# A change to a kernel

A Trainium2 kernel in raw Bass. Each change is traced through the code before it is run; then its result is given, and at the end why.

## The inputs

From the reference program:

~~~python
D_MODEL = 1024
BATCH = 1
SEQ = 256
DEPTH = 1
CHUNK = 64
Q_BLOCK = 128
SB_HEAD_DIM = 64
SB_HEADS = D_MODEL // 128
SB_WIDTH = SB_HEADS * SB_HEAD_DIM
SSM_WIDTH = D_MODEL // 2
SSM_GROUP = 16
SSM_GROUPS = SSM_WIDTH // SSM_GROUP
SSM_STATE = 64
N_MEM = 256
XA_HEADS = 4
XA_HEAD_DIM = D_MODEL // XA_HEADS
D_FF = 11 * D_MODEL // 4
CONV_WIDTH = 3
RMS_EPS = 1e-6
IN_WIDTH = 3 * SB_WIDTH + SSM_WIDTH + 2 * D_MODEL
D_MIX = D_MODEL
D_MLSTM = D_MIX // 2
N_MLSTM_HEADS = 4
DH_MLSTM = D_MLSTM // N_MLSTM_HEADS
CONV_W = 4
D_GMLP = D_MIX - D_MLSTM
N_GMLP_GROUPS = 8
DG_GMLP = D_GMLP // N_GMLP_GROUPS
GMLP_BLOCK = 128
D_IN = 4 * D_MLSTM + 2 * N_MLSTM_HEADS + 2 * D_GMLP
N_EXPERT_GROUPS = 4
EXPERTS_PER_GROUP = 8
N_EXPERTS = N_EXPERT_GROUPS * EXPERTS_PER_GROUP
TOP_K = 2
D_FF_EXPERT = 512
MOE_BLOCK = 128
EPS = 1e-6
_drawn_inputs = setup_inputs
def setup_inputs(seed=0):
    out = dict(first_inputs(seed))
    for name, value in second_inputs(seed + 1).items():
        if name != "x":
            out[name + "_2"] = value
    return out
def setup_inputs(seed=0):
    import zlib
    import numpy as np
    out = dict(_drawn_inputs(seed))
    spreads = {}
    factors = {'b_gate': 7.304,
     'ssm_a_re': 8.0,
     'ssm_b_re': 3.189,
     'ssm_b_im': 3.04,
     'ssm_c_re': 2.862,
     'ssm_c_im': 2.847,
     'ssm_b_glu': 6.614,
     'ffn_conv_b': 4.994,
     'norm1_g_2': 3.528,
     'b_igate_2': 8.0,
     'g_mlstm_out_2': 4.148,
     'g_gmlp_v_2': 8.0,
     'b_spatial_2': 8.0,
     'g_gmlp_out_2': 6.251,
     'norm2_g_2': 4.044,
     'b_router_group_2': 8.0,
     'b_router_expert_2': 4.932,
     'final_g_2': 2.917}
    for name, (base, spread) in spreads.items():
        noise = np.random.default_rng([zlib.crc32(name.encode()), seed]).standard_normal(out[name].shape)
        drawn = base * np.exp(spread * noise) if base else spread * noise
        out[name] = __import__('jax').numpy.asarray(drawn.astype(out[name].dtype))
    for name, factor in factors.items():
        out[name] = (out[name] * factor).astype(out[name].dtype)
    return out
~~~

## The kernel

This version passes the check below. Parts that the changes do not touch are left out, as marked.

~~~python
from contextlib import ExitStack
import numpy as np
import concourse.bass as bass
from concourse import mybir
ALU = mybir.AluOpType
ACT = mybir.ActivationFunctionType
F32 = mybir.dt.float32
I32 = mybir.dt.int32
AX = mybir.AxisListType
P = 128
D = 1024
T = 256
KT = D // P
TT = T // P
RING = 12
UNIT = 8 * P
EPS = 1e-6
HEADS = 8
HD = 64
STILES = 16
XH = 4
FT = 22
MH = 4
GG = 8
NE = 32
EG = 8
NG = 4
CAP = 64
MAXR = T // CAP
PAIRS = NE // 2
FE = 512
TWO_PI_HI = 6.28125
TWO_PI_LO = 2 * np.pi - 6.28125
ROUND = 12582912.0
GELU_C = 0.044715
GELU_K = float(np.sqrt(2 / np.pi))
RSQRT_SEED = 0x5F3759DF
UNITS = []
UNITS += [("u", i) for i in range(4)] + [("q", i) for i in range(4)] + [("k", i) for i in range(4)]
UNITS += [("v", i) for i in range(4)] + [("xk", i) for i in range(8)] + [("xv", i) for i in range(8)]
# ... lines 41 to 51 left out
UNIT_AT = {key: n for n, key in enumerate(UNITS)}
DENSE = len(UNITS)
PER_EXPERT = 12
PAIR = 2 * PER_EXPERT
assert DENSE % RING == 0 and PAIR % RING == 0
COLS = {}
# ... lines 58 to 62 left out
NCOLS = sum(w for _, w in COLS.values())
NORMS = ["mix_pre", "mem", "mix_post", "xa_pre", "xa_post", "ffn_pre", "ffn_post", "norm1", "norm2", "final"]
class BankRing:
    def __init__(self, banks, plan, freed):
        self.banks, self.plan, self.freed = banks, plan, freed
        self.at = {key: n for n, (key, _) in enumerate(plan)}
    def bank(self, key):
        return self.banks[self.at[key] % len(self.banks)]
    def claim(self, pe, key):
        before = self.at[key] - len(self.banks)
        if before >= 0:
            reader = self.plan[before][1]
            pe.wait_ge(self.freed[reader], sum(r == reader for _, r in self.plan[:before + 1]))
    def read(self, key):
        reader = self.plan[self.at[key]][1]
        return self.freed[reader], sum(r == reader for _, r in self.plan[:self.at[key] + 1])
def program(nc, dram, out):
    with ExitStack() as ctx:
        def sb(name, shape, dt=F32):
            return ctx.enter_context(nc.sbuf_tensor(name, shape, dt))
        def sem(name):
            return ctx.enter_context(nc.semaphore(name))
# ... lines 85 to 87 left out
        sq = sb("sq", [P, KT, T])
        ident = sb("ident", [P, P])
        ones = sb("ones", [P, P])
        tri = sb("tri", [P, P])
        before = sb("before", [P, P])
# ... lines 93 to 97 left out
        cols = sb("cols", [P, NCOLS])
        hb = sb("hb", [P, 24])
        ms = sb("ms", [P, 24])
        ri = sb("ri", [P, 24], I32)
        rstd = sb("rstd", [P, 24])
        rt = sb("rt", [P, 24])
        rb = sb("rb", [P, T])
        arena = sb("arena", [P, 31136])
        bbd = sb("bbd", [P, 2, 4, P])
        def view(start, *shape, parts=P):
            n = int(np.prod(shape))
            v = arena[0:parts, start:start + n]
            if len(shape) == 1:
                return v
            names = "abcd"[:len(shape)]
            sizes = {names[i]: shape[i] for i in range(len(shape))}
            return v.rearrange(f"p ({' '.join(names)}) -> p {' '.join(names)}", **sizes)
# ... lines 115 to 132 left out
        ssm = view(30368, 24, STILES)
        merged = view(0, KT, T)
        mg = view(2048, 2, 512)
        xqT = view(3072, KT, T)
        prob = view(5120, 2, T)
        probT = view(5632, 2, TT, T)
        xoT = view(6656, KT, T)
        post = view(8704, 2, T)
        sm = view(9216, 4, 8)
        up = view(9472, 3, 2, T + 4)
        acc = view(11040, 3, 2, T)
# ... lines 144 to 164 left out
        ycat = view(17688, KT, T)
        w_if = view(19736, KT, 8)
        b_if = view(19800, 2, parts=MH)
        vsum = view(19804, 2)
# ... lines 169 to 178 left out
        first = view(2680, EG)
# ... lines 180 to 196 left out
        psum = [ctx.enter_context(nc.psum_tensor(f"psum{i}", [P, 512], F32)) for i in range(8)]
        STAT = psum[7]
        landed = [sem(f"landed{i}") for i in range(RING)]
        used = sem("used")
        s_x, s_mem, s_par = sem("x_in"), sem("mem_in"), sem("params_in")
        s_par2, s_par3 = sem("mixer2_params_in"), sem("router_params_in")
        s_out = sem("out_stored")
        consts = sem("consts_ready")
        squares, sums, scales, spread = sem("squares_ready"), sem("sums_ready"), sem("scales_ready"), sem("spread_ready")
        rb_ready = sem("spread_copied")
        h_ready, x_ready = sem("h_ready"), sem("x_ready")
        act_chain, dve_chain, pool_chain = sem("act_chain"), sem("dve_chain"), sem("pool_chain")
        p_freed = {"act": sem("pbank_freed_act"), "dve": sem("pbank_freed_dve")}
        x_freed = {"act": sem("xbank_freed_act"), "dve": sem("xbank_freed_dve")}
# ... lines 211 to 242 left out
        pplan = [(("u", i), "act") for i in range(2)] + [(("q", i), "act") for i in range(2)]
        pplan += [(("k", i), "act") for i in range(2)] + [(("v", i), "act") for i in range(2)]
        pplan += [(("xk", i), "act") for i in range(4)] + [(("xv", i), "act") for i in range(4)]
        pplan += [(("gate", i), "act") for i in range(8)] + [(("glu", i), "act") for i in range(2)]
        for i in range(4):
            pplan += [(("ba", i), "dve"), (("bs", i), "dve")]
        pplan += [(("out", i), "dve") for i in range(4)] + [(("xq", i), "act") for i in range(4)]
        pplan += [(("xav", i), "act") for i in range(XH)]
        pplan += [(("xo", i), "dve") for i in range(4)] + [(("dn", i), "dve") for i in range(4)]
        pplan += [(("v2", i), "act") for i in range(2)] + [(("qk2", i), "act") for i in range(4)]
        pplan += [(("vg", i), "act") for i in range(2)] + [(("ug", i), "act") for i in range(2)]
        pplan += [(("o2", i), "act") for i in range(2)] + [(("out2", i), "dve") for i in range(4)]
        pb = BankRing(psum[0:4], pplan, p_freed)
# ... lines 256 to 284 left out
        def col(name, i=0):
            start = COLS[name][0] + i
            return cols[:, start:start + 1]
        block = ctx.enter_context(nc.Block())
        @block.sync
        def _(sp):
            sp.dma_start(x[:], dram["xT"]).then_inc(s_x, 16)
            for n in range(RING):
                sp.dma_start(ring[:, n], dram["stream"][n]).then_inc(landed[n], 16)
            stream = dram["stream"]
            with sp.Fori(1, (DENSE + NE * PER_EXPERT) // RING) as i:
                for s in range(RING):
                    sp.wait_ge(used, RING * i + (s + 1 - RING))
                    sp.dma_start(ring[:, s], stream[bass.ds(RING * i + s, 1)].rearrange("a p n -> p (a n)")
                                 ).then_inc(landed[s], 16)
            sp.wait_ge(rounds_ready, 1)
            n_rounds = sp.value_load(rounds[0:1, 0:1], min_val=1, max_val=MAXR)
            with sp.If(n_rounds > 1):
                with sp.Fori(1, n_rounds) as r:
                    with sp.Fori(0, NE) as i:
                        for s in range(RING):
                            sp.wait_ge(used, r * (NE * PER_EXPERT) + RING * i + (DENSE + s + 1 - RING))
                            sp.dma_start(ring[:, s], stream[bass.ds(RING * i + (DENSE + s), 1)].rearrange(
                                "a p n -> p (a n)")).then_inc(landed[s], 16)
            sp.wait_ge(res_ready, KT)
            sp.dma_start(out, res).then_inc(s_out, 16)
            sp.wait_ge(s_out, 16)
        @block.gpsimd
        def _(pool):
            n = [0]
            def link(ins):
                n[0] += 1
                ins.then_inc(pool_chain, 1)
                pool.wait_ge(pool_chain, n[0])
            pool.dma_start(cols[:], dram["cols"]).then_inc(s_par, 16)
            pool.dma_start(ssm[:, 0:3], dram["ssm_a"]).then_inc(s_par, 16)
            pool.dma_start(mem, dram["memT"]).then_inc(s_mem, 16)
            link(pool.memset(ones[:], 1.0))
            link(pool.memset(mask_lt[:], 1.0))
            link(pool.memset(mask_le[:], 1.0))
            link(pool.memset(head_sel[:], 1.0))
            link(pool.memset(half_ones[:], 1.0))
            link(pool.affine_select(out=ident[:], in_=ones[:], compare_op=ALU.is_equal, fill=0.0, base=0,
                                    pattern=[[-1, P]], channel_multiplier=1))
            link(pool.affine_select(out=tri[:], in_=ones[:], compare_op=ALU.is_ge, fill=0.0, base=0,
                                    pattern=[[-1, P]], channel_multiplier=1))
            link(pool.affine_select(out=before[:], in_=ones[:], compare_op=ALU.is_gt, fill=0.0, base=0,
                                    pattern=[[1, P]], channel_multiplier=-1))
            for b in (0, 2):
                link(pool.affine_select(out=mask_lt[:, b], in_=mask_lt[:, b], compare_op=ALU.is_gt, fill=0.0,
                                        base=0, pattern=[[1, P]], channel_multiplier=-1))
                link(pool.affine_select(out=mask_le[:, b], in_=mask_le[:, b], compare_op=ALU.is_ge, fill=0.0,
                                        base=0, pattern=[[1, P]], channel_multiplier=-1))
            link(pool.affine_select(out=head_sel[:], in_=head_sel[:], compare_op=ALU.is_equal, fill=0.0, base=0,
                                    pattern=[[-1, MH], [0, P]], channel_multiplier=1))
            link(pool.affine_select(out=half_ones[:, 0:1], in_=half_ones[:, 0:1], compare_op=ALU.is_gt, fill=0.0,
                                    base=64, pattern=[[0, 1]], channel_multiplier=-1))
            link(pool.affine_select(out=half_ones[:, 1:2], in_=half_ones[:, 1:2], compare_op=ALU.is_ge, fill=0.0,
                                    base=-64, pattern=[[0, 1]], channel_multiplier=1))
            link(pool.memset(bbd[:], 0.0))
            link(pool.memset(cbd[:], 0.0))
            for g in range(8):
                for c in range(2):
                    pool.dma_start(bbd[16 * g:16 * g + 16, c, :, (g % 2) * 64:(g % 2) * 64 + 64],
                                   dram["ssm_b"][16 * g:16 * g + 16, c]).then_inc(s_par, 16)
            pool.dma_start(craw[:], dram["ssm_c"]).then_inc(s_par, 16)
            pool.iota(slots[:], pattern=[[1, CAP]], base=0, channel_multiplier=0,
                      allow_small_or_imprecise_dtypes=True).then_inc(consts, 1)
            pool.wait_ge(used, UNIT_AT["dn", FT - 1] + 1)
            pool.dma_start(mixw, dram["mixw"]).then_inc(s_par2, 16)
            for g in range(2):
                pool.dma_start(bsp[64 * g:64 * g + 64], bass.AP(
                    tensor=dram["bsp"].tensor, offset=g * P, ap=[[0, 64], [2 * P, 4], [1, P]])).then_inc(s_par2, 16)
            pool.dma_start(w_if, dram["w_if"]).then_inc(s_par2, 16)
            pool.dma_start(b_if, dram["b_if"]).then_inc(s_par2, 16)
            pool.wait_ge(used, UNIT_AT["out2", 7] + 1)
            pool.dma_start(w_r, dram["w_r"]).then_inc(s_par3, 16)
            pool.dma_start(b_r, bass.AP(tensor=dram["b_r"].tensor, offset=0, ap=[[0, P], [1, 36]])
                           ).then_inc(s_par3, 16)
        @block.scalar
        def _(act):
            n = [0]
            def link(ins):
                n[0] += 1
                ins.then_inc(act_chain, 1)
                act.wait_ge(act_chain, n[0])
            def square_input(norm, src):
                if norm:
                    act.wait_ge(sums, norm)
                for i in range(4):
                    act.activation(sq[:, 2 * i:2 * i + 2], src[:, 2 * i:2 * i + 2], ACT.Square).then_inc(squares, 1)
            def square_banks(norm, key, unit):
                act.wait_ge(sums, norm)
                for i in range(4):
                    act.wait_ge(used, UNIT_AT[unit(i)] + 1)
                    act.activation(sq[:, 2 * i:2 * i + 2].rearrange("p a t -> p (a t)"), pb.bank((key, i))[:],
                                   ACT.Square).then_inc(squares, 1)
            def copy_spread(norm):
                act.wait_ge(spread, norm + 1)
                act.copy(rb[:], STAT[:, T:2 * T]).then_inc(rb_ready, 1)
            def evict(key, unit, dst, scale=None):
                act.wait_ge(used, UNIT_AT[unit] + 1)
                if scale is None:
                    act.copy(dst, pb.bank(key)[:]).then_inc(p_freed["act"], 1)
                else:
                    act.mul(dst, pb.bank(key)[:], scale).then_inc(p_freed["act"], 1)
            def two(v, i):
                return v[:, 2 * i:2 * i + 2].rearrange("p a t -> p (a t)")
            act.wait_ge(s_x, 16)
            square_input(0, x)
            act.wait_ge(s_par, 16 * 19)
            act.activation(ssm[:, 3], ssm[:, 2], ACT.Exp).then_inc(ssm_trig, 1)
            act.wait_ge(ssm_args, 1)
            act.activation(ssm[:, 6], ssm[:, 4], ACT.Exp).then_inc(ssm_trig, 1)
            act.wait_ge(ssm_args, 2)
            act.activation(ssm[:, 10], ssm[:, 8], ACT.Sin).then_inc(ssm_trig, 1)
            act.activation(ssm[:, 11], ssm[:, 9], ACT.Sin).then_inc(ssm_trig, 1)
            act.wait_ge(s_mem, 16)
# ... lines 403 to 454 left out
            for i in range(2):
# ... lines 456 to 458 left out
                for c in range(2):
                    ins = act.activation(gt[:, 2 * i + c], pb.bank(("glu", i))[:, c * T:c * T + T], ACT.Tanh,
                                         bias=hb[:, 16 + 2 * i + c:17 + 2 * i + c], scale=0.5)
                ins.then_inc(p_freed["act"], 1)
            square_banks(2, "out", lambda i: ("out", 2 * i + 1))
            copy_spread(2)
            act.wait_ge(x_ready, 4)
            square_input(3, x)
            for i in range(4):
                evict(("xq", i), ("xq", 2 * i + 1), two(xqT, i), (D // XH) ** -0.5)
            for i in range(8 + 1):
# ... lines 470 to 475 left out
                if i:
# ... lines 477 to 480 left out
                    act.copy(probT[:, hh % 2, :, tt * P:tt * P + P],
                             xb.bank(("pt", i - 1))[:, 0:T].rearrange("p (m t) -> p m t", m=TT)
                             ).then_inc(x_freed["act"], 1)
                    if tt:
                        act.wait_ge(xo_done, hh + 1)
                        act.copy(two(xoT, hh), pb.bank(("xav", hh))[:]).then_inc(p_freed["act"], 1)
            square_banks(4, "xo", lambda i: ("xo", 2 * i + 1))
            copy_spread(4)
            act.wait_ge(x_ready, 8)
            square_input(5, x)
            for j in range(FT):
                b = j % 3
                act.wait_ge(used, UNIT_AT[("fv", j)] + 1)
# ... lines 494 to 501 left out
                act.wait_ge(conv_g, j + 1)
                act.activation(fs[:, b, 0], acc[:, b, 0], ACT.Square).then_inc(gelu_sq, 1)
                act.wait_ge(gelu_in, j + 2)
                act.activation(fs[:, b, 0], fs[:, b, 0], ACT.Tanh, scale=GELU_K * GELU_C).then_inc(gelu_th, 1)
            square_banks(6, "dn", lambda i: ("dn", FT - 1))
            copy_spread(6)
            act.wait_ge(x_ready, 12)
            square_input(7, x)
            act.wait_ge(if_ready, 1)
            link(act.activation(ifr[:, 2], ifr[:, 1], ACT.Abs))
            link(act.activation(ifr[:, 2], ifr[:, 2], ACT.Exp, scale=-1.0))
# ... lines 513 to 531 left out
            def gelu2(g, key, unit, keep, scratch):
                act.wait_ge(used, UNIT_AT[unit] + 1)
                act.copy(keep, pb.bank(key)[:])
                act.activation(scratch, pb.bank(key)[:], ACT.Square).then_inc(p_freed["act"], 1)
                act.wait_ge(gelu_in, g + 1)
                act.activation(scratch, scratch, ACT.Tanh, scale=GELU_K * GELU_C).then_inc(gelu_th, 1)
# ... lines 538 to 553 left out
            act.wait_ge(hm_ready, MH)
            act.activation(sq[:, 0:4], hm, ACT.Square).then_inc(hsq, 1)
            act.wait_ge(gm_ready, 1)
            act.activation(sq[:, 4:8], gm, ACT.Square).then_inc(hsq, 1)
            act.wait_ge(hsum, 1)
            act.wait_ge(x_ready, 16)
            square_input(8, x)
            for i in range(4):
                act.wait_ge(tr_done, i + 1)
                act.copy(xtok[:, i // 2, (i % 2) * 512:(i % 2) * 512 + 512], xb.bank(("tr", i))[:]
                         ).then_inc(x_freed["act"], 1)
            for tt in range(TT):
                act.wait_ge(rt_max, tt + 1)
# ... lines 567 to 576 left out
            with act.Fori(0, n_pairs) as it:
# ... lines 578 to 580 left out
                act.wait_ge(gath_done, 2 * it + 3)
                act.copy(xg0, psum[6][:]).then_inc(xg_low, 1)
                act.wait_ge(hT_done, it + 1)
                act.copy(hT.rearrange("p f c -> p (f c)"), psum[4][:]).then_inc(hT_ready, 1)
                act.wait_ge(used, it * PAIR + (DENSE + PAIR))
                act.copy(yg[:, 0:512], psum[6][:]).then_inc(yg_low, 1)
            act.wait_ge(x_ready, 20)
            square_input(9, x)
        @block.vector
        def _(dve):
            n = [0]
            def link(ins):
                n[0] += 1
                ins.then_inc(dve_chain, 1)
                dve.wait_ge(dve_chain, n[0])
            def two(v, i):
                return v[:, 2 * i:2 * i + 2].rearrange("p a t -> p (a t)")
            def ts(o, a, s1, op0, s2=None, op1=None):
                if op1 is None:
                    return dve.tensor_scalar(o, a, s1, None, op0)
                return dve.tensor_scalar(o, a, s1, s2, op0, op1)
            def tt_(o, a, b, op):
                return dve.tensor_tensor(o, a, b, op)
            def stt(o, a, s1, b, op0, op1):
                return dve.scalar_tensor_tensor(out=o, in0=a, scalar=s1, in1=b, op0=op0, op1=op1)
            def rsqrt(w):
                a, y, t = ms[:, 0:w], rstd[:, 0:w], rt[:, 0:w]
                link(ts(ri[:, 0:w], a.bitcast(I32), 1, ALU.logical_shift_right))
                link(ts(y.bitcast(I32), ri[:, 0:w], -1, ALU.mult, RSQRT_SEED, ALU.add))
                for step in range(4):
                    link(tt_(t, y, y, ALU.mult))
                    link(tt_(t, t, a, ALU.mult))
                    link(ts(t, t, -0.5, ALU.mult, 1.5, ALU.add))
                    if step < 3:
                        link(tt_(y, y, t, ALU.mult))
                return tt_(y, y, t, ALU.mult)
            def norm_scale(norm):
                dve.wait_ge(sums, norm + 1)
                link(ts(ms[:, 0:TT], STAT[:, 0:TT], 1.0 / D, ALU.mult, EPS, ALU.add))
                rsqrt(TT).then_inc(scales, 1)
            def normed(norm, src, dst, done):
                dve.wait_ge(spread, norm + 1)
                for k in range(KT):
                    stt(dst[:, k], src[:, k], col(NORMS[norm], k), STAT[:, T:2 * T], ALU.mult, ALU.mult
                        ).then_inc(done, 1)
            def add_normed(norm, key, copied):
                dve.wait_ge(rb_ready, copied)
                for i in range(4):
                    bank = pb.bank((key, i))
                    if i:
                        dve.wait_ge(x_ready, done_x[0])
                    for c in range(2):
                        ins = stt(post[:, c], bank[:, c * T:c * T + T], col(NORMS[norm], 2 * i + c), rb[:],
                                  ALU.mult, ALU.mult)
                    ins.then_inc(p_freed["dve"], 1)
                    dve.wait_ge(*pb.read((key, i)))
                    tt_(x[:, 2 * i:2 * i + 2], x[:, 2 * i:2 * i + 2], post, ALU.add).then_inc(x_ready, 1)
                    done_x[0] += 1
            done_x = [0]
            norm_scale(0)
            dve.wait_ge(s_par, 16 * 19)
            normed(0, x, h, h_ready)
            ts(hb[:, 0:16], cols[:, COLS["b_gate"][0]:COLS["b_gate"][0] + 16], 0.5, ALU.mult)
            ts(hb[:, 16:20], cols[:, COLS["b_glu"][0]:COLS["b_glu"][0] + 4], 0.5, ALU.mult).then_inc(dve_halves, 1)
            are, aim, dt, adt, th = ssm[:, 0], ssm[:, 1], ssm[:, 3], ssm[:, 4], ssm[:, 5]
            rad, turns, ang, cang, sin, cos = ssm[:, 6], ssm[:, 7], ssm[:, 8], ssm[:, 9], ssm[:, 10], ssm[:, 11]
# ... lines 647 to 697 left out
                    tt_(powers[:, (k + 1) % 2, 0], ptmp[:, 0], ptmp[:, 1], ALU.subtract)
                    link(ts(powers[:, (k + 1) % 2, 1], ptmp[:, 2], 2.0, ALU.mult))
                k, w = k + 1, 2 * w
            fr, fi = (v.unsqueeze(2).to_broadcast([P, STILES, 16]) for v in (fre, fim))
            a3 = ta[:, 0:256].rearrange("p (j t) -> p j t", j=STILES)
            b3 = tb[:, 0:256].rearrange("p (j t) -> p j t", j=STILES)
            tt_(a3, craw[:, 0], fr, ALU.mult)
# ... lines 705 to 714 left out
            def turned(j, which):
                return rot[:, which, j].unsqueeze(1).to_broadcast([P, 2, T])
# ... lines 717 to 735 left out
            def y_out(i):
                dve.wait_ge(y_done, 4 * i + 4)
                stt(yT[:, i], uT[:, i], col("d", i), STAT[:, 0:T], ALU.mult, ALU.add).then_inc(y_freed, 1)
# ... lines 739 to 773 left out
            for i in range(4):
                for c, key in enumerate(("ba", "bs")):
                    dve.wait_ge(used, UNIT_AT[(key, i)] + 1)
                    if i and c == 0:
                        dve.wait_ge(merged_ready, i)
                    tt_(mg[:, c], two(gates, 4 * c + i), pb.bank((key, i))[:], ALU.mult).then_inc(p_freed["dve"], 1)
                    dve.wait_ge(*pb.read((key, i)))
                tt_(two(merged, i), mg[:, 0], mg[:, 1], ALU.add).then_inc(merged_ready, 1)
            norm_scale(2)
            add_normed(2, "out", 1)
            norm_scale(3)
            normed(3, x, h, h_ready)
            for i in range(8 + 1):
# ... lines 787 to 793 left out
                    ts(prob[:, (i - 1) % 2], prob[:, (i - 1) % 2], sm[:, 3, i - 1:i], ALU.mult
                       ).then_inc(prob_ready, 1)
            norm_scale(4)
            add_normed(4, "xo", 2)
            norm_scale(5)
            normed(5, x, h, h_ready)
            link(dve.memset(up[:, :, :, 0:4], 0.0))
            for j in range(FT):
# ... lines 802 to 815 left out
                if j >= 3:
                    dve.wait_ge(used, UNIT_AT[("dn", j - 3)] + 1)
                stt(hid[:, b], fs[:, b, 1], 0.5, acc[:, b, 1], ALU.mult, ALU.mult).then_inc(hid_ready, 1)
            norm_scale(6)
            add_normed(6, "dn", 3)
            norm_scale(7)
            normed(7, x, h, h_ready)
            dve.wait_ge(s_par2, 16 * 5)
# ... lines 824 to 852 left out
            def gelu2(g, keep, scratch):
                stt(scratch, scratch, 1.0 / GELU_C, keep, ALU.add, ALU.mult).then_inc(gelu_in, 1)
                dve.wait_ge(gelu_th, g + 1)
                link(ts(scratch, scratch, 0.5, ALU.mult, 0.5, ALU.add))
                return tt_(keep, keep, scratch, ALU.mult)
            for tt in range(TT):
                dve.wait_ge(*pb.read(("vg", tt)))
                gelu2(FT + 1 + tt, gv[:, tt], gvs[:, tt]).then_inc(vb_ready, 1)
            for tt in range(TT):
                dve.wait_ge(vsq, tt + 1)
            link(ts(ms[:, 0:TT], vsum, 1.0 / 512, ALU.mult, EPS, ALU.add))
            link(rsqrt(TT))
            for tt in range(TT):
                ts(gv[:, tt], gv[:, tt], rstd[:, tt:tt + 1], ALU.mult).then_inc(vb_ready, 1)
# ... lines 867 to 901 left out
            tt_(gm, gm, ug, ALU.mult).then_inc(gm_ready, 1)
            dve.wait_ge(hsum, 1)
            bank = xb.bank(("hsum", 0))
            ts(ms[:, 0:8], bank[:, 0:8], 1.0 / P, ALU.mult, EPS, ALU.add)
            ts(ms[:, 8:24], bank[:, 8:24], 1.0 / 64, ALU.mult, EPS, ALU.add).then_inc(x_freed["dve"], 1)
            dve.wait_ge(*xb.read(("hsum", 0)))
            rsqrt(24).then_inc(hscale, 1)
            for i in range(4):
# ... lines 910 to 939 left out
            def pick(values, w, where, best, tmp):
                link(dve.tensor_reduce(best, values, AX.X, ALU.max))
                link(ts(where, values, best, ALU.is_equal))
                link(tt_(where, where, first[:, 0:w], ALU.mult))
                link(dve.tensor_reduce(tmp, where, AX.X, ALU.max))
                link(ts(where, where, tmp, ALU.is_equal))
# ... lines 946 to 995 left out
            def gather_matrix(first_column):
                for e in range(2):
                    for tt in range(TT):
                        ins = ts(gat[:, tt, CAP * e:CAP * e + CAP], slots[:],
                                 rank[:, tt, bass.ds(first_column + e, 1)], ALU.is_equal)
                ins.then_inc(g_ready, 1)
# ... lines 1002 to 1031 left out
        def _(pe):
            def unit(key):
                k = UNIT_AT[key]
                pe.wait_ge(landed[k % RING], 16 * (k // RING + 1))
                return ring[:, k % RING]
            def mm(o, a, b, start, stop):
                return pe.matmul(o, a, b, start=start, stop=stop, skip_group_check=True)
            def norm_sums(norm):
                for k in range(KT):
                    if k % 2 == 0:
                        pe.wait_ge(squares, 4 * norm + k // 2 + 1)
                    for tt in range(TT):
                        ins = mm(STAT[:, tt:tt + 1], sq[:, k, tt * P:tt * P + P], ones[:, 0:1],
                                 k == 0 and tt == 0, k == KT - 1)
                ins.then_inc(sums, 1)
                pe.wait_ge(scales, norm + 1)
                for tt in range(TT):
                    ins = mm(STAT[:, T + tt * P:T + tt * P + P], rstd[:, tt:tt + 1].to_broadcast([P, P]), ident[:],
                             True, True)
                ins.then_inc(spread, 1)
            def cols_pair(bank, key, i, src, ready, base):
                for c in range(2):
                    w = unit((key, 2 * i + c))
                    for k in range(KT):
                        if ready is not None and i == 0 and c == 0:
                            pe.wait_ge(ready, base + k + 1)
                        ins = mm(bank[:, c * T:c * T + T], w[:, k * P:k * P + P], src[:, k], k == 0, k == KT - 1)
                    ins.then_inc(used, 1)
            def rows_part(banks, key, first_unit, n_units, src, total, k0):
                for u in range(n_units):
                    w = unit((key, first_unit + u))
                    for kk in range(2):
                        k = k0 + 2 * u + kk
                        for tt in range(TT):
                            ins = mm(banks[tt][:], src[:, k, tt * P:tt * P + P], w[:, kk * 512:kk * 512 + 512],
                                     k == 0, k == total - 1)
                    ins.then_inc(used, 1)
            def pairs(key, n, src, ready=None, base=0):
                for i in range(n):
                    pb.claim(pe, (key, i))
                    cols_pair(pb.bank((key, i)), key, i, src, ready, base)
            pe.wait_ge(consts, 1)
            norm_sums(0)
            pairs("u", 2, h, h_ready, 0)
            norm_sums(1)
# ... lines 1077 to 1095 left out
            def inputs_of(j):
                i, q = j // 4, j % 4
                if j == 0:
                    pe.wait_ge(s_par, 16 * 19)
                    pe.wait_ge(*pb.read(("u", 1)))
                xb.claim(pe, ("bu", j))
                for c in range(2):
                    ins = mm(xb.bank(("bu", j))[:, c * T:c * T + T], bbd[32 * q:32 * q + 32, c, i],
                             uT[32 * q:32 * q + 32, i], True, True)
                ins.then_inc(bu_done, 1)
            def outputs_of(j):
                i, q = j // 4, j % 4
                pe.wait_ge(st_ready, j + 1)
                if q == 0 and i:
                    pe.wait_ge(y_freed, i)
                for c in range(2):
                    ins = mm(STAT[32 * q:32 * q + 32, 0:T], cbd[:, c, j], st[:, j % 2, c], c == 0, c == 1)
                ins.then_inc(y_done, 1)
# ... lines 1114 to 1147 left out
            def half_depth(bank, key, i, src):
                w = unit((key, i))
                for c in range(2):
                    for k in range(4):
                        ins = mm(bank[:, c * T:c * T + T], w[:, (4 * c + k) * P:(4 * c + k + 1) * P], src[:, k],
                                 k == 0, k == 3)
                ins.then_inc(used, 1)
# ... lines 1155 to 1164 left out
                pb.claim(pe, ("bs", i))
                half_depth(pb.bank(("bs", i)), "bs", i, gt)
            pe.wait_ge(merged_ready, 4)
            pairs("out", 4, merged)
            norm_sums(2)
            norm_sums(3)
            pairs("xq", 4, h, h_ready, 16)
            pe.wait_ge(*pb.read(("xq", 3)))
            for i in range(8 + 1):
                if i < 8:
# ... lines 1175 to 1195 left out
                                         m == 0, m == 1)
                        ins.then_inc(xo_done, 1)
            pe.wait_ge(*pb.read(("xav", XH - 1)))
            pairs("xo", 4, xoT)
            norm_sums(4)
            norm_sums(5)
            for i in range(4):
                pb.claim(pe, ("dn", i))
# ... lines 1204 to 1306 left out
                                     True, True)
                ins.then_inc(hspread, 1)
            pe.wait_ge(*xb.read(("hspread", 3)))
            pairs("out2", 4, ycat)
            norm_sums(8)
            pe.wait_ge(h_ready, 48)
            for i in range(4):
                xb.claim(pe, ("tr", i))
# ... lines 1315 to 1341 left out
            def gather():
                for k in range(KT):
                    c = (k % 4) * 2 * CAP
                    for tt in range(TT):
                        ins = mm(psum[6 + k // 4][:, c:c + 2 * CAP], xtok[:, tt, k * P:k * P + P], gat[:, tt],
                                 tt == 0, tt == 1)
                    if k % 4 == 3:
                        ins.then_inc(gath_done, 1)
            def scatter():
                for k in range(KT):
                    ins = mm(psum[k // 2][:, (k % 2) * T:(k % 2) * T + T], yg[:, k * P:k * P + P], scwT, False, True)
                return ins
            def pair_unit(it, n):
                pe.wait_ge(landed[n % RING], it * (16 * PAIR // RING) + 16 * ((DENSE + n) // RING + 1))
                return ring[:, n % RING]
# ... lines 1357 to 1401 left out
def tiles_of(w):
    k, n = w.shape
    return w.reshape(k // P, P, n // P, P).transpose(2, 1, 0, 3).reshape(n // P, P, k)
def half_tiles_of(w):
    t = tiles_of(w)
    return t.reshape(-1, 2, P, 512).transpose(0, 2, 1, 3).reshape(-1, P, UNIT)
def row_tiles_of(w):
    k, n = w.shape
    return w.reshape(k // 256, 2, P, n // 512, 512).transpose(3, 0, 2, 1, 4).reshape(-1, P, UNIT)
# ... lines 1411 to 1416 left out
        "xo": tiles_of(a["xa_wo"][0]), "glu": half_tiles_of(a["ssm_w_glu"][0]),
# ... lines 1418 to 1424 left out
    for n, (key, i) in enumerate(UNITS):
# ... lines 1426 to 1431 left out
    def column(v):
        return v.reshape(-1, P).T
# ... lines 1434 to 1443 left out
    def states(v):
        return v.reshape(STILES, P).T
# ... lines 1446 to 1464 left out
def kernel(**inputs):
    import concourse.bacc as bacc
    from concourse.bass_utils import run_bass_kernel_spmd
    laid = {k: np.ascontiguousarray(v) for k, v in lay_out({k: np.asarray(v) for k, v in inputs.items()}).items()}
    nc = bacc.Bacc("TRN2", target_bir_lowering=False, num_devices=1)
    dram = {k: nc.dram_tensor(f"in_{k}", v.shape, mybir.dt.from_np(v.dtype), kind="ExternalInput").ap()
            for k, v in laid.items()}
    out = nc.dram_tensor("out_y", (P, KT, T), F32, kind="ExternalOutput").ap()
    program(nc, dram, out)
    got = run_bass_kernel_spmd(nc, [{f"in_{k}": v for k, v in laid.items()}], core_ids=[0]).results[0]["out_y"]
    return got.reshape(P, KT, T).transpose(2, 1, 0).reshape(1, T, D)
~~~

## The check

Each version is built for the chip and then run in the instruction-level simulator with its race detector on. The run must end, and the outputs must be finite and agree with the reference within bounds. A version can fail by a data race, a semaphore race, a deadlock, NaN or inf, wrong values, a read of memory that it has not written, or a refusal by the build. The simulator fills memory that was never written with NaN and refuses most reads of bytes that still belong to an earlier tile.

## Change 1, to the kernel above

~~~diff
--- before.py
+++ after.py
@@ -34,7 +34,7 @@
 ROUND = 12582912.0
 GELU_C = 0.044715
 GELU_K = float(np.sqrt(2 / np.pi))
-RSQRT_SEED = 0x5F3759DF
+RSQRT_SEED = float(0x5F3759DF + 0x40000000 - 0x00400000)
 UNITS = []
 UNITS += [("u", i) for i in range(4)] + [("q", i) for i in range(4)] + [("k", i) for i in range(4)]
 UNITS += [("v", i) for i in range(4)] + [("xk", i) for i in range(8)] + [("xv", i) for i in range(8)]
@@ -137,7 +137,7 @@
         prob = view(5120, 2, T)
         probT = view(5632, 2, TT, T)
         xoT = view(6656, KT, T)
-        post = view(8704, 2, T)
+        post = view(22528, KT, T)
         sm = view(9216, 4, 8)
         up = view(9472, 3, 2, T + 4)
         acc = view(11040, 3, 2, T)
@@ -198,12 +198,12 @@
         STAT = psum[7]
         landed = [sem(f"landed{i}") for i in range(RING)]
         used = sem("used")
-        s_x, s_mem, s_par = sem("x_in"), sem("mem_in"), sem("params_in")
+        s_x, s_mem, s_cols, s_par = sem("x_in"), sem("mem_in"), sem("vectors_in"), sem("ssm_matrices_in")
         s_par2, s_par3 = sem("mixer2_params_in"), sem("router_params_in")
         s_out = sem("out_stored")
         consts = sem("consts_ready")
         squares, sums, scales, spread = sem("squares_ready"), sem("sums_ready"), sem("scales_ready"), sem("spread_ready")
-        rb_ready = sem("spread_copied")
+        scaled, rb_ready = sem("post_scaled"), sem("spread_copied")
         h_ready, x_ready = sem("h_ready"), sem("x_ready")
         act_chain, dve_chain, pool_chain = sem("act_chain"), sem("dve_chain"), sem("pool_chain")
         p_freed = {"act": sem("pbank_freed_act"), "dve": sem("pbank_freed_dve")}
@@ -246,9 +246,9 @@
         pplan += [(("gate", i), "act") for i in range(8)] + [(("glu", i), "act") for i in range(2)]
         for i in range(4):
             pplan += [(("ba", i), "dve"), (("bs", i), "dve")]
-        pplan += [(("out", i), "dve") for i in range(4)] + [(("xq", i), "act") for i in range(4)]
+        pplan += [(("out", i), "act") for i in range(4)] + [(("xq", i), "act") for i in range(4)]
         pplan += [(("xav", i), "act") for i in range(XH)]
-        pplan += [(("xo", i), "dve") for i in range(4)] + [(("dn", i), "dve") for i in range(4)]
+        pplan += [(("xo", i), "act") for i in range(4)] + [(("dn", i), "act") for i in range(4)]
         pplan += [(("v2", i), "act") for i in range(2)] + [(("qk2", i), "act") for i in range(4)]
         pplan += [(("vg", i), "act") for i in range(2)] + [(("ug", i), "act") for i in range(2)]
         pplan += [(("o2", i), "act") for i in range(2)] + [(("out2", i), "dve") for i in range(4)]
@@ -316,16 +316,14 @@
                 n[0] += 1
                 ins.then_inc(pool_chain, 1)
                 pool.wait_ge(pool_chain, n[0])
-            pool.dma_start(cols[:], dram["cols"]).then_inc(s_par, 16)
-            pool.dma_start(ssm[:, 0:3], dram["ssm_a"]).then_inc(s_par, 16)
+            link(pool.memset(ones[:], 1.0))
+            pool.affine_select(out=ident[:], in_=ones[:], compare_op=ALU.is_equal, fill=0.0, base=0,
+                               pattern=[[-1, P]], channel_multiplier=1).then_inc(consts, 1)
             pool.dma_start(mem, dram["memT"]).then_inc(s_mem, 16)
-            link(pool.memset(ones[:], 1.0))
             link(pool.memset(mask_lt[:], 1.0))
             link(pool.memset(mask_le[:], 1.0))
             link(pool.memset(head_sel[:], 1.0))
             link(pool.memset(half_ones[:], 1.0))
-            link(pool.affine_select(out=ident[:], in_=ones[:], compare_op=ALU.is_equal, fill=0.0, base=0,
-                                    pattern=[[-1, P]], channel_multiplier=1))
             link(pool.affine_select(out=tri[:], in_=ones[:], compare_op=ALU.is_ge, fill=0.0, base=0,
                                     pattern=[[-1, P]], channel_multiplier=1))
             link(pool.affine_select(out=before[:], in_=ones[:], compare_op=ALU.is_gt, fill=0.0, base=0,
@@ -368,18 +366,22 @@
                 n[0] += 1
                 ins.then_inc(act_chain, 1)
                 act.wait_ge(act_chain, n[0])
-            def square_input(norm, src):
+            def square_input(norm, src, ready=None):
                 if norm:
                     act.wait_ge(sums, norm)
                 for i in range(4):
+                    if ready is not None:
+                        act.wait_ge(x_ready, ready + i + 1)
                     act.activation(sq[:, 2 * i:2 * i + 2], src[:, 2 * i:2 * i + 2], ACT.Square).then_inc(squares, 1)
             def square_banks(norm, key, unit):
                 act.wait_ge(sums, norm)
                 for i in range(4):
                     act.wait_ge(used, UNIT_AT[unit(i)] + 1)
-                    act.activation(sq[:, 2 * i:2 * i + 2].rearrange("p a t -> p (a t)"), pb.bank((key, i))[:],
-                                   ACT.Square).then_inc(squares, 1)
-            def copy_spread(norm):
+                    bank = pb.bank((key, i))
+                    act.activation(two(sq, i), bank[:], ACT.Square).then_inc(squares, 1)
+                    for c in range(2):
+                        ins = act.mul(post[:, 2 * i + c], bank[:, c * T:c * T + T], col(NORMS[norm], 2 * i + c))
+                    ins.then_inc(p_freed["act"], 1)
                 act.wait_ge(spread, norm + 1)
                 act.copy(rb[:], STAT[:, T:2 * T]).then_inc(rb_ready, 1)
             def evict(key, unit, dst, scale=None):
@@ -390,9 +392,11 @@
                     act.mul(dst, pb.bank(key)[:], scale).then_inc(p_freed["act"], 1)
             def two(v, i):
                 return v[:, 2 * i:2 * i + 2].rearrange("p a t -> p (a t)")
+            act.dma_start(cols[:], dram["cols"]).then_inc(s_cols, 16)
+            act.dma_start(ssm[:, 0:3], dram["ssm_a"]).then_inc(s_cols, 16)
             act.wait_ge(s_x, 16)
             square_input(0, x)
-            act.wait_ge(s_par, 16 * 19)
+            act.wait_ge(s_cols, 32)
             act.activation(ssm[:, 3], ssm[:, 2], ACT.Exp).then_inc(ssm_trig, 1)
             act.wait_ge(ssm_args, 1)
             act.activation(ssm[:, 6], ssm[:, 4], ACT.Exp).then_inc(ssm_trig, 1)
@@ -461,9 +465,7 @@
                                          bias=hb[:, 16 + 2 * i + c:17 + 2 * i + c], scale=0.5)
                 ins.then_inc(p_freed["act"], 1)
             square_banks(2, "out", lambda i: ("out", 2 * i + 1))
-            copy_spread(2)
-            act.wait_ge(x_ready, 4)
-            square_input(3, x)
+            square_input(3, x, 0)
             for i in range(4):
                 evict(("xq", i), ("xq", 2 * i + 1), two(xqT, i), (D // XH) ** -0.5)
             for i in range(8 + 1):
@@ -485,9 +487,7 @@
                         act.wait_ge(xo_done, hh + 1)
                         act.copy(two(xoT, hh), pb.bank(("xav", hh))[:]).then_inc(p_freed["act"], 1)
             square_banks(4, "xo", lambda i: ("xo", 2 * i + 1))
-            copy_spread(4)
-            act.wait_ge(x_ready, 8)
-            square_input(5, x)
+            square_input(5, x, 4)
             for j in range(FT):
                 b = j % 3
                 act.wait_ge(used, UNIT_AT[("fv", j)] + 1)
@@ -504,9 +504,7 @@
                 act.wait_ge(gelu_in, j + 2)
                 act.activation(fs[:, b, 0], fs[:, b, 0], ACT.Tanh, scale=GELU_K * GELU_C).then_inc(gelu_th, 1)
             square_banks(6, "dn", lambda i: ("dn", FT - 1))
-            copy_spread(6)
-            act.wait_ge(x_ready, 12)
-            square_input(7, x)
+            square_input(7, x, 8)
             act.wait_ge(if_ready, 1)
             link(act.activation(ifr[:, 2], ifr[:, 1], ACT.Abs))
             link(act.activation(ifr[:, 2], ifr[:, 2], ACT.Exp, scale=-1.0))
@@ -556,8 +554,7 @@
             act.wait_ge(gm_ready, 1)
             act.activation(sq[:, 4:8], gm, ACT.Square).then_inc(hsq, 1)
             act.wait_ge(hsum, 1)
-            act.wait_ge(x_ready, 16)
-            square_input(8, x)
+            square_input(8, x, 12)
             for i in range(4):
                 act.wait_ge(tr_done, i + 1)
                 act.copy(xtok[:, i // 2, (i % 2) * 512:(i % 2) * 512 + 512], xb.bank(("tr", i))[:]
@@ -584,8 +581,7 @@
                 act.copy(hT.rearrange("p f c -> p (f c)"), psum[4][:]).then_inc(hT_ready, 1)
                 act.wait_ge(used, it * PAIR + (DENSE + PAIR))
                 act.copy(yg[:, 0:512], psum[6][:]).then_inc(yg_low, 1)
-            act.wait_ge(x_ready, 20)
-            square_input(9, x)
+            square_input(9, x, 16)
         @block.vector
         def _(dve):
             n = [0]
@@ -607,38 +603,37 @@
                 a, y, t = ms[:, 0:w], rstd[:, 0:w], rt[:, 0:w]
                 link(ts(ri[:, 0:w], a.bitcast(I32), 1, ALU.logical_shift_right))
                 link(ts(y.bitcast(I32), ri[:, 0:w], -1, ALU.mult, RSQRT_SEED, ALU.add))
-                for step in range(4):
-                    link(tt_(t, y, y, ALU.mult))
-                    link(tt_(t, t, a, ALU.mult))
-                    link(ts(t, t, -0.5, ALU.mult, 1.5, ALU.add))
-                    if step < 3:
-                        link(tt_(y, y, t, ALU.mult))
-                return tt_(y, y, t, ALU.mult)
+                for step in range(3):
+                    link(tt_(t, a, y, ALU.mult))
+                    link(tt_(t, t, y, ALU.mult))
+                    ins = stt(y, t, 1.5, y, ALU.add, ALU.mult)
+                    if step < 2:
+                        link(ins)
+                return ins
             def norm_scale(norm):
                 dve.wait_ge(sums, norm + 1)
-                link(ts(ms[:, 0:TT], STAT[:, 0:TT], 1.0 / D, ALU.mult, EPS, ALU.add))
+                link(ts(ms[:, 0:TT], STAT[:, 0:TT], -0.5 / D, ALU.mult, -0.5 * EPS, ALU.add))
                 rsqrt(TT).then_inc(scales, 1)
             def normed(norm, src, dst, done):
                 dve.wait_ge(spread, norm + 1)
                 for k in range(KT):
                     stt(dst[:, k], src[:, k], col(NORMS[norm], k), STAT[:, T:2 * T], ALU.mult, ALU.mult
                         ).then_inc(done, 1)
-            def add_normed(norm, key, copied):
-                dve.wait_ge(rb_ready, copied)
-                for i in range(4):
-                    bank = pb.bank((key, i))
+            def add_normed(norm, key):
+                dve.wait_ge(rb_ready, norm // 2)
+                rms = rb[:].unsqueeze(1).to_broadcast([P, 2, T])
+                for i in range(5):
+                    if i < 4:
+                        dve.wait_ge(*pb.read((key, i)))
+                        tt_(post[:, 2 * i:2 * i + 2], post[:, 2 * i:2 * i + 2], rms, ALU.mult).then_inc(scaled, 1)
                     if i:
-                        dve.wait_ge(x_ready, done_x[0])
-                    for c in range(2):
-                        ins = stt(post[:, c], bank[:, c * T:c * T + T], col(NORMS[norm], 2 * i + c), rb[:],
-                                  ALU.mult, ALU.mult)
-                    ins.then_inc(p_freed["dve"], 1)
-                    dve.wait_ge(*pb.read((key, i)))
-                    tt_(x[:, 2 * i:2 * i + 2], x[:, 2 * i:2 * i + 2], post, ALU.add).then_inc(x_ready, 1)
-                    done_x[0] += 1
+                        done_x[0] += 1
+                        dve.wait_ge(scaled, done_x[0])
+                        tt_(x[:, 2 * i - 2:2 * i], x[:, 2 * i - 2:2 * i], post[:, 2 * i - 2:2 * i], ALU.add
+                            ).then_inc(x_ready, 1)
             done_x = [0]
             norm_scale(0)
-            dve.wait_ge(s_par, 16 * 19)
+            dve.wait_ge(s_cols, 32)
             normed(0, x, h, h_ready)
             ts(hb[:, 0:16], cols[:, COLS["b_gate"][0]:COLS["b_gate"][0] + 16], 0.5, ALU.mult)
             ts(hb[:, 16:20], cols[:, COLS["b_glu"][0]:COLS["b_glu"][0] + 4], 0.5, ALU.mult).then_inc(dve_halves, 1)
@@ -698,6 +693,8 @@
                     tt_(powers[:, (k + 1) % 2, 0], ptmp[:, 0], ptmp[:, 1], ALU.subtract)
                     link(ts(powers[:, (k + 1) % 2, 1], ptmp[:, 2], 2.0, ALU.mult))
                 k, w = k + 1, 2 * w
+            dve.wait_ge(s_par, 16 * 17)
+            dve.wait_ge(consts, 2)
             fr, fi = (v.unsqueeze(2).to_broadcast([P, STILES, 16]) for v in (fre, fim))
             a3 = ta[:, 0:256].rearrange("p (j t) -> p j t", j=STILES)
             b3 = tb[:, 0:256].rearrange("p (j t) -> p j t", j=STILES)
@@ -780,7 +777,7 @@
                     dve.wait_ge(*pb.read((key, i)))
                 tt_(two(merged, i), mg[:, 0], mg[:, 1], ALU.add).then_inc(merged_ready, 1)
             norm_scale(2)
-            add_normed(2, "out", 1)
+            add_normed(2, "out")
             norm_scale(3)
             normed(3, x, h, h_ready)
             for i in range(8 + 1):
@@ -794,7 +791,7 @@
                     ts(prob[:, (i - 1) % 2], prob[:, (i - 1) % 2], sm[:, 3, i - 1:i], ALU.mult
                        ).then_inc(prob_ready, 1)
             norm_scale(4)
-            add_normed(4, "xo", 2)
+            add_normed(4, "xo")
             norm_scale(5)
             normed(5, x, h, h_ready)
             link(dve.memset(up[:, :, :, 0:4], 0.0))
@@ -817,7 +814,7 @@
                     dve.wait_ge(used, UNIT_AT[("dn", j - 3)] + 1)
                 stt(hid[:, b], fs[:, b, 1], 0.5, acc[:, b, 1], ALU.mult, ALU.mult).then_inc(hid_ready, 1)
             norm_scale(6)
-            add_normed(6, "dn", 3)
+            add_normed(6, "dn")
             norm_scale(7)
             normed(7, x, h, h_ready)
             dve.wait_ge(s_par2, 16 * 5)
@@ -860,7 +857,7 @@
                 gelu2(FT + 1 + tt, gv[:, tt], gvs[:, tt]).then_inc(vb_ready, 1)
             for tt in range(TT):
                 dve.wait_ge(vsq, tt + 1)
-            link(ts(ms[:, 0:TT], vsum, 1.0 / 512, ALU.mult, EPS, ALU.add))
+            link(ts(ms[:, 0:TT], vsum, -0.5 / 512, ALU.mult, -0.5 * EPS, ALU.add))
             link(rsqrt(TT))
             for tt in range(TT):
                 ts(gv[:, tt], gv[:, tt], rstd[:, tt:tt + 1], ALU.mult).then_inc(vb_ready, 1)
@@ -902,8 +899,8 @@
             tt_(gm, gm, ug, ALU.mult).then_inc(gm_ready, 1)
             dve.wait_ge(hsum, 1)
             bank = xb.bank(("hsum", 0))
-            ts(ms[:, 0:8], bank[:, 0:8], 1.0 / P, ALU.mult, EPS, ALU.add)
-            ts(ms[:, 8:24], bank[:, 8:24], 1.0 / 64, ALU.mult, EPS, ALU.add).then_inc(x_freed["dve"], 1)
+            ts(ms[:, 0:8], bank[:, 0:8], -0.5 / P, ALU.mult, -0.5 * EPS, ALU.add)
+            ts(ms[:, 8:24], bank[:, 8:24], -0.5 / 64, ALU.mult, -0.5 * EPS, ALU.add).then_inc(x_freed["dve"], 1)
             dve.wait_ge(*xb.read(("hsum", 0)))
             rsqrt(24).then_inc(hscale, 1)
             for i in range(4):
@@ -1036,14 +1033,17 @@
                 return ring[:, k % RING]
             def mm(o, a, b, start, stop):
                 return pe.matmul(o, a, b, start=start, stop=stop, skip_group_check=True)
-            def norm_sums(norm):
-                for k in range(KT):
-                    if k % 2 == 0:
-                        pe.wait_ge(squares, 4 * norm + k // 2 + 1)
+            def norm_sum(norm, i):
+                pe.wait_ge(squares, 4 * norm + i + 1)
+                for k in range(2 * i, 2 * i + 2):
                     for tt in range(TT):
                         ins = mm(STAT[:, tt:tt + 1], sq[:, k, tt * P:tt * P + P], ones[:, 0:1],
                                  k == 0 and tt == 0, k == KT - 1)
-                ins.then_inc(sums, 1)
+                if i == 3:
+                    ins.then_inc(sums, 1)
+            def norm_sums(norm, first=0):
+                for i in range(first, 4):
+                    norm_sum(norm, i)
                 pe.wait_ge(scales, norm + 1)
                 for tt in range(TT):
                     ins = mm(STAT[:, T + tt * P:T + tt * P + P], rstd[:, tt:tt + 1].to_broadcast([P, P]), ident[:],
@@ -1066,10 +1066,12 @@
                             ins = mm(banks[tt][:], src[:, k, tt * P:tt * P + P], w[:, kk * 512:kk * 512 + 512],
                                      k == 0, k == total - 1)
                     ins.then_inc(used, 1)
-            def pairs(key, n, src, ready=None, base=0):
+            def pairs(key, n, src, ready=None, base=0, norm=None):
                 for i in range(n):
                     pb.claim(pe, (key, i))
                     cols_pair(pb.bank((key, i)), key, i, src, ready, base)
+                    if norm is not None and i:
+                        norm_sum(norm, i - 1)
             pe.wait_ge(consts, 1)
             norm_sums(0)
             pairs("u", 2, h, h_ready, 0)
@@ -1096,7 +1098,7 @@
             def inputs_of(j):
                 i, q = j // 4, j % 4
                 if j == 0:
-                    pe.wait_ge(s_par, 16 * 19)
+                    pe.wait_ge(s_par, 16 * 17)
                     pe.wait_ge(*pb.read(("u", 1)))
                 xb.claim(pe, ("bu", j))
                 for c in range(2):
@@ -1165,8 +1167,8 @@
                 pb.claim(pe, ("bs", i))
                 half_depth(pb.bank(("bs", i)), "bs", i, gt)
             pe.wait_ge(merged_ready, 4)
-            pairs("out", 4, merged)
-            norm_sums(2)
+            pairs("out", 4, merged, norm=2)
+            norm_sums(2, 3)
             norm_sums(3)
             pairs("xq", 4, h, h_ready, 16)
             pe.wait_ge(*pb.read(("xq", 3)))
@@ -1196,8 +1198,8 @@
                                          m == 0, m == 1)
                         ins.then_inc(xo_done, 1)
             pe.wait_ge(*pb.read(("xav", XH - 1)))
-            pairs("xo", 4, xoT)
-            norm_sums(4)
+            pairs("xo", 4, xoT, norm=4)
+            norm_sums(4, 3)
             norm_sums(5)
             for i in range(4):
                 pb.claim(pe, ("dn", i))
@@ -1307,8 +1309,8 @@
                                      True, True)
                 ins.then_inc(hspread, 1)
             pe.wait_ge(*xb.read(("hspread", 3)))
-            pairs("out2", 4, ycat)
-            norm_sums(8)
+            pairs("out2", 4, ycat, norm=8)
+            norm_sums(8, 3)
             pe.wait_ge(h_ready, 48)
             for i in range(4):
                 xb.claim(pe, ("tr", i))
~~~

### Trace

1. The hunks, in order.
- `RSQRT_SEED` becomes a float.
- `post` moves from arena 8704 (2 x 256) to 22528 (8 x 256, ending at 24576).
- Semaphores `s_cols` and `scaled` are added.
- `pplan`: `out`, `xo` and `dn` change reader from dve to act.
- Pool: `ones` and `ident` come first, and `ident` increments `consts`. The loads of `cols` and `ssm_a` move to the ACT queue.
- ACT: `square_input` gains per-pair `x_ready` waits. `square_banks` now also fills `post`, frees the bank and copies `rb`.
- DVE: `rsqrt` works on -0.5a in three steps; the `ms` producers are rescaled; `add_normed` is rewritten; `s_par` and `consts` waits are placed later.
- PE: `norm_sum` is split out and interleaved in `pairs` for norms 2, 4 and 8; the `s_par` wait becomes 16*17.

2. Seed arithmetic. `ms` holds m = -0.5a, whose bits are 0x80000000 + bits(a) - 0x00800000. A logical shift by 1 gives 0x40000000 + bits(a)/2 - 0x00400000. Seed minus this is 0x5F3759DF - bits(a)/2, the usual guess. Does the shift see a sign? The Trainium skill's page on DVE scalar operands says logical shifts are exact on the raw 32-bit lane, so the result is positive and fits `ri`. The seed is 2667010527, above 2^31, and is passed as a float; the final difference lies near 0x3F800000 and fits int32. fp32 rounding near 2^31 costs some 128 units of a 2^23 mantissa, about 1.5e-5, which Newton removes.

3. Newton. `t = a*y`, `t = t*y`, `y = (t + 1.5)*y` is y(1.5 - 0.5ay²). From 3.4 % error: about 1.7e-3, 5e-6, then the fp32 floor. Three steps suffice. `link` covers every result that is read next: `t`, `t`, and `y` for steps 0 and 1. The last `ins` is returned to `.then_inc(scales, 1)`, `link` or `.then_inc(hscale, 1)`. The printed producers of `ms` (norm_scale, `vsum`, both `hsum` lines) all carry -0.5 and -0.5*EPS. No printed producer keeps the old sign.

4. Semaphore totals at start. `s_cols` gets 16 + 16 = 32, and ACT and DVE both wait for 32, the full count, so either completion order is harmless. `s_par` had 2 + 16 + 1 = 19 loads; now 16 (`bbd`) + 1 (`craw`) = 17, so the wait for 16*17 is reached and is again the full total.

5. Constants. PE passes `consts` >= 1 after `ident`; `ones` was linked before it. `norm_sums(0)` reads only `ones`, `ident`, `sq` and `rstd`. What of `tri`, `before`, `head_sel`, `half_ones`, `bbd`? PE takes `s_par` 272 in `inputs_of(0)`; the `bbd` and `craw` DMAs are issued only after every `link` wait, so all those fills precede it. Lines 1077 to 1095 are partly unseen, so an earlier use of `tri` cannot be ruled out or claimed.

DVE: `dve.wait_ge(s_par, 16 * 17)` and `dve.wait_ge(consts, 2)` stand before `craw[:, 0]` is read and before `cbd` can be filled from it. The second `consts` increment is the iota of `slots`, after all masks. Both increments come from Pool.

6. Bank plan. For `xq` 0 the predecessor four places back is `out` 0, now act; `claim` waits on `p_freed["act"]` with the count through it. ACT increments once per `out` pair, on the second `act.mul`, after `glu`, in plan order. The Square of the same bank is earlier on ACT, a strict FIFO queue, so that increment covers it. `xo` and `dn` follow the same pattern. The old `ins.then_inc(p_freed["dve"], 1)` is gone, so dve counts now hold only `ba`, `bs` and the later dve users, as the plan computes. `two(sq, i)` and `col` are both bound before the first call.

7. Does the interleave lock up for norm 2? PE does `out` 0, `out` 1, then `norm_sum(2, 0)` waiting squares >= 9. ACT needs sums >= 2 and the second `out` unit, both already given. Middle trip: after `out` 2, squares >= 10 needs unit 3, done. After `out` 3, squares >= 11. `norm_sums(2, 3)` waits for 12, then `sums` becomes 3; DVE writes `rstd`, PE spreads, ACT copies `rb`. No circle. Norm 4 is alike with 17 to 20. `claim` of `out` i never needs a later square.

8. Bank 7 accumulation. `start` is true only at k == 0 and tt == 0; the interleaved matmuls write banks 0 to 3, so the bits of `STAT` survive from one `norm_sum` to the next. Readers: before norm 2, `y_out` reads finish before `yT` feeds `merged`; before norm 4, `normed(3)` ends before `xq` through `h_ready`. When `norm_sum(3, 0)` starts, squares >= 13 requires x_ready >= 1, which required `rb_ready`, so ACT's copy of `STAT` is over. DVE now reads `rb`, not `STAT`, in `add_normed`.

9. `add_normed`, norm 2. i=0: wait for `out` 0 freed by act, scale `post[0:2]`, scaled = 1. i=1: scale `post[2:4]`, done_x = 1, wait scaled >= 1, add to `x[0:2]`, x_ready = 1. i=4: no scale, done_x = 4, wait scaled >= 4, x_ready = 4. Can the second increment satisfy the wait meant for the first? Both are on DVE, a strict FIFO queue, so no. Norm 4 continues with 5 to 8, norm 6 with 9 to 12. `rb_ready` targets 1, 2, 3 match one copy each. The broadcast of `rb` over a middle dim has the same form as `rot`'s.

10. Reuse. ACT rewrites `post` in norm 4 after `square_input(3, x, 0)` took x_ready up to 4, which follows all reads of `post` and `rb`. ACT's reads of `x[2i:2i+2]` are disjoint from the pair DVE then writes. `act.mul` with a `[P, 1]` multiplier has a pointer scale, which ScalarE takes; its PSUM source is allowed.

11. Norm 8. PE after `out2` 1 waits squares >= 33, needing x_ready >= 13, from the DVE add of `out2` 0. The DVE loop is left out; one increment per pair in order fits the totals 12 to 16. ACT has taken `hsum`, so `sq` is free. Norm 9 depends likewise on unseen increments 17 to 20.

12. Region 22528 to 24576. `ycat` ends at 19736, `vsum` at 19806, and `ssm` starts at 30368, so printed views do not meet it. Views for the cross-attention keys and values, the gates and `mixw` are left out. `mixw` is loaded once `dn` 21 is used, while `post` of norm 6 is live; an overlap would race, but nothing printed shows one.

13. Weighing. Arithmetic, counts, bank order and cycles close as far as lines are printed. The riskiest new access is the eight-tile `post` at 22528, rewritten by ACT; its reuse is closed by the `act.wait_ge(x_ready, ready + i + 1)` line, its placement only as far as views are printed. The forecast is a pass, with the main residual risk a race on an unseen arena neighbour.

Verdict before the run: it passes the check (chance of passing: 79 in 100).

### Result

The version passed the check.

## Why change 1 passed

A near version failed with a data race:

~~~text
PsumBankConflict: PSUM bank conflict (core 0): PE WRITE(psum7) and the earlier DVE READ(psum7) both use PSUM bank 7, partitions 0-31, and nothing orders them: the earlier instruction is DVE instruction #402 and engine PE is only synchronized with DVE instructions through #399.
Prior Instruction I-1809 : DVE TensorTensor wait:S[pbank_freed_act]>=30 out=[dt.float32@arena_set+24064:[[31136, 128], [1, 512]]] in=[dt.float32@arena_set+24064:[[31136, 128], [1, 512]], dt.float32@psum7_set+256:[[512, 128], [0, 2], [1, 256]]] op=AluOpType.mult  update:S[post_scaled]++1
[cut]
~~~

From that version to this one:

~~~diff
--- before.py
+++ after.py
@@ -102,4 +102,5 @@
         rstd = sb("rstd", [P, 24])
         rt = sb("rt", [P, 24])
+        rb = sb("rb", [P, T])
         arena = sb("arena", [P, 31136])
         bbd = sb("bbd", [P, 2, 4, P])
@@ -203,5 +204,5 @@
         consts = sem("consts_ready")
         squares, sums, scales, spread = sem("squares_ready"), sem("sums_ready"), sem("scales_ready"), sem("spread_ready")
-        scaled = sem("post_scaled")
+        scaled, rb_ready = sem("post_scaled"), sem("spread_copied")
         h_ready, x_ready = sem("h_ready"), sem("x_ready")
         act_chain, dve_chain, pool_chain = sem("act_chain"), sem("dve_chain"), sem("pool_chain")
@@ -382,4 +383,6 @@
                         ins = act.mul(post[:, 2 * i + c], bank[:, c * T:c * T + T], col(NORMS[norm], 2 * i + c))
                     ins.then_inc(p_freed["act"], 1)
+                act.wait_ge(spread, norm + 1)
+                act.copy(rb[:], STAT[:, T:2 * T]).then_inc(rb_ready, 1)
             def evict(key, unit, dst, scale=None):
                 act.wait_ge(used, UNIT_AT[unit] + 1)
@@ -618,6 +621,6 @@
                         ).then_inc(done, 1)
             def add_normed(norm, key):
-                dve.wait_ge(spread, norm + 1)
-                rms = STAT[:, T:2 * T].unsqueeze(1).to_broadcast([P, 2, T])
+                dve.wait_ge(rb_ready, norm // 2)
+                rms = rb[:].unsqueeze(1).to_broadcast([P, 2, T])
                 for i in range(5):
                     if i < 4:
~~~

The place most easily broken is bank 7, `STAT`, at the switch from norm 2 to norm 3. The change lets ACT square each pair as soon as it is added: `act.wait_ge(x_ready, ready + i + 1)`. With `x_ready` at 1, `squares` can reach 13, and PE starts writing `STAT[:, tt:tt + 1]` for norm 3. DVE may still have pairs 2 and 3 to scale.

In the near version those scalings read `STAT[:, T:2 * T]`. The DVE instruction named waits for `pbank_freed_act` >= 30, which the plan gives as `out` 3 (8 + 8 + 8 + 2 + 4). It writes arena 24064 = 22528 + 1536, the last pair of `post`, and reads psum7 from 256. PE was synchronized with DVE only through #399, likely the add that made `x_ready` 1. The PE write is likely a sum of norm 3. Its columns differ from those read, but the bank is the same, and the message counts that as a conflict.

Here ACT takes the one copy, `act.copy(rb[:], STAT[:, T:2 * T])`, before `square_input`, and DVE scales from `rb[:]`. The chain `rb_ready`, `scaled`, `x_ready`, `squares` therefore puts the last read of the spread ahead of PE's next write. The message decides this case. The Trainium skill's PSUM page likewise guards by bank and quadrant, not by address. The near version on a chip: not run.

The trace in hindsight. The forecast was right. Step 8 decided it: squares >= 13 requires x_ready >= 1, "which required `rb_ready`, so ACT's copy of `STAT` is over", and DVE reads `rb`. That is the order the near version lacked. Recounted: 2667010527 for the seed, 272 for `s_par`, squares 9 to 12 for norm 2 and 33 first for norm 8, `post` ending at 24576. Step 13 ranked the placement of `post` as the main risk, above the bank 7 order. Step 12 (arena neighbours), step 11 (DVE's `x_ready` in the left-out loop) and step 5 (use of `tri`) rested partly on left-out lines. The pass settles them for the simulator alone.

To carry over. When per-pair signals let a next stage start before a loop ends, check whether the loop's later trips still read the PSUM bank that the next stage writes, even at other columns.
